# Encoder layers with dilated, windowed and latent attention branches

A Trainium2 kernel in raw Bass, and a series of changes to it. Each change is traced through the code, then its result is given.

Each engine runs its own program, a prologue followed by a `Fori` over `DEPTH` layers, and semaphore counts that grow with `L` order the engines. In the prologue SP loads the eight tiles of x into `y`, ACT and DVE normalise them, PE transposes them into PSUM, and GpSimd's queue copies x to `out_d`. In a layer SP streams weight pieces, ACT and DVE split operands into a high and a low fp16 part, PE multiplies the parts into PSUM, and GpSimd gates the results in `y`. At the layer's end SP brings the residual tiles from `out_d` into `xb`, DVE adds the new term, SP stores the sum, and the tiles are normalised for the next layer. The columns of `pp` serve in turn as `xb`, `prob`, `xn` and the latents.

## The inputs

The reference program's inputs, by name, type and shape:

~~~text
x: float32 [1, 1024, 1024]
positions: int32 [1, 1024]
pre_norm: float32 [2, 1024]
w_in: float32 [2, 1024, 2848]
q_a_norm: float32 [2, 256]
kv_a_norm: float32 [2, 128]
w_uq: float32 [2, 256, 576]
w_ukv: float32 [2, 128, 768]
sink: float32 [2, 6]
w_o: float32 [2, 1024, 1024]
post_norm: float32 [2, 1024]
~~~

## The kernel

This version passes the check below. Parts that the changes do not touch are left out, as marked.

~~~python
import math
from contextlib import ExitStack
import concourse.bass as bass
import numpy as np
from concourse import mybir
ALU = mybir.AluOpType
ACT = mybir.ActivationFunctionType
AXES = mybir.AxisListType
F32 = mybir.dt.float32
F16 = mybir.dt.float16
I32 = mybir.dt.int32
P = 128
EPS = 1e-6
HEAD = 64
A_HEADS, B_HEADS, B_KV, C_HEADS = 4, 6, 2, 6
GROUP = 3
ROPE, HALF_ROPE = 32, 16
C_QK = HEAD + ROPE
Q_LORA, KV_LORA = 256, 128
PATTERNS = ((128, 1), (512, 4), (2048, 16))
B_WINDOW = 128
THETA = 10000.0
N_ALIBI = A_HEADS + B_HEADS
FAR = 1e30
W_SCALE = 32.0
UP_SCALE = 16.0
def alibi_slopes():
    s = 2.0 ** (-8.0 * np.arange(1, N_ALIBI + 1) / N_ALIBI)
    return s[B_HEADS:], s[:B_HEADS]
def penalty_tables(seq):
    slopes_a, slopes_b = alibi_slopes()
    rows = np.arange(P)[:, None]
    dist = np.abs(np.arange(2 * seq - P)[None, :] - (seq - P) - rows)
    times = sum(((dist % d == 0) & (dist <= w // 2)).astype(np.int64) for w, d in PATTERNS)
    log = np.log(np.maximum(times, 1))
    a = np.stack([np.where(times > 0, s * dist - log, FAR) for s in slopes_a], axis=1)
    near = np.abs(np.arange(3 * P)[None, :] - P - rows)
    b = np.stack([np.where(near <= B_WINDOW, s * near, FAR) for s in slopes_b], axis=1)
    return a.astype(np.float32), b.astype(np.float32)
def rope_frequencies():
    return (THETA ** (-2.0 * np.arange(HALF_ROPE) / ROPE)).astype(np.float32)
def encoder_kernel(nc, x, positions, pre_norm, w_in, q_a_norm, kv_a_norm, w_uq, w_ukv, sink, w_o, post_norm,
                   table_a, table_b, freq, eye, out):
    DEPTH, D, D_IN = w_in.shape
    SEQ = x.shape[1]
    TILES = SEQ // P
    KT = D // P
    SPAN = 2 * SEQ - P
    A_W, B_W, C_W = A_HEADS * HEAD, B_HEADS * HEAD, C_HEADS * HEAD
    assert SEQ == 1024 and D == 1024 and TILES == KT == 8
    CUTS = [0, 512, 1024, 1536, 2048, 2464, 2848]
    CHUNKS = 6
    assert CUTS[-1] == D_IN
    GATE = {1: (A_W, A_W, 0), 3: (2 * HEAD, B_W, A_W), 5: (0, C_W, A_W + B_W)}
    GROUPS = 8
    PROJ = CHUNKS * GROUPS
    PIECES = [("in", c, h) for c in range(CHUNKS) for h in range(2)] + [("up", 6, 0)]
    PIECES += [("out", c, h) for c in (7, 8) for h in range(2)]
    NP = len(PIECES)
    FIRST_PIECE = {c: min(i for i, p in enumerate(PIECES) if p[1] == c) for c in range(9)}
    UQ = C_HEADS * C_QK
    UKV = C_HEADS * 2 * HEAD
    UP_COLS = 2 * UQ + UKV
    UNITS = [("A", t, h) for t in range(TILES) for h in range(A_HEADS)]
    UNITS += [("B", t, h) for t in range(TILES) for h in range(B_HEADS)]
    UNITS += [("C", t, h) for t in range(TILES) for h in range(C_HEADS)]
    NU = len(UNITS)
    FROM = {"A": 0, "B": TILES * A_HEADS, "C": TILES * (A_HEADS + B_HEADS)}
    UPTO = {"A": FROM["B"], "B": FROM["C"], "C": NU}
    def key_tiles(u):
        branch, t, _ = UNITS[u]
        return range(max(t - 1, 0), min(t + 2, TILES)) if branch == "B" else range(TILES)
    HALVES = []
    HALF_FROM = []
# ... lines 75 to 79 left out
    NH = len(HALVES)
    def heads_of(u):
        return A_HEADS if UNITS[u][0] == "A" else GROUP
    OUT_GROUPS = []
# ... lines 84 to 87 left out
    NG = len(OUT_GROUPS)
    GROUP_OF = {u + i: g for g, (u, n) in enumerate(OUT_GROUPS) for i in range(n)}
    B_GROUPS = [g for g, (u, n) in enumerate(OUT_GROUPS) if UNITS[u][0] == "B"]
    SPLITS = [4, 12, 20, 28]
    KV_STEPS = 3 * 2 + TILES
    with ExitStack() as ctx:
        def sb(name, cols, dt=F32):
            return ctx.enter_context(nc.sbuf_tensor(name, [P, cols], dt))
        def sem(name):
            return ctx.enter_context(nc.semaphore(name))
# ... lines 98 to 129 left out
        def zpart(start_bytes, shape, rows=P):
            n = int(np.prod(shape))
            v = zh[0:rows, start_bytes // 2:start_bytes // 2 + n]
            names = "abcd"[:len(shape)]
            return v.rearrange(f"p ({' '.join(names)}) -> p {' '.join(names)}",
                               **{k: s for k, s in zip(names[:-1], shape[:-1])})
# ... lines 136 to 142 left out
        v_b = zpart(20 * K1, [TILES, B_KV, 2 * HEAD])
        tab_b = z[:, 8192:8192 + B_HEADS * 3 * P].rearrange("p (h s) -> p h s", h=B_HEADS)
        q_c = [zpart(0, [C_HEADS, SEQ]), zpart(12 * K1, [C_HEADS, SEQ])]
        k_c = [zpart(24 * K1, [C_HEADS, SEQ]), zpart(36 * K1, [C_HEADS, SEQ])]
        v_c = zpart(48 * K1, [TILES, C_HEADS, 2 * HEAD])
        prob = [pp[:, 1024 * i:1024 * (i + 1)] for i in range(2)]
        turned_sb = [[pp[:, 2048 + 1024 * i + 512 * j:2048 + 1024 * i + 512 * (j + 1)].bitcast(F16)
                      .rearrange("p (b q) -> p b q", q=P) for j in range(2)] for i in range(2)]
        xb = prob
        xn = [pp[:, 2048 + 1024 * i:2048 + 1024 * (i + 1)] for i in range(2)]
        lat = [pp[:, 1536 * i:1536 * (i + 1)].bitcast(F16).rearrange("p (k s) -> p k s", k=3) for i in range(2)]
        LAT = Q_LORA + KV_LORA + ROPE
        lat_f = [pp[:, 3072 + LAT * i:3072 + LAT * (i + 1)] for i in range(2)]
        qf = [scratch[:, UQ * i:UQ * (i + 1)].rearrange("p (h d) -> p h d", h=C_HEADS) for i in range(2)]
        o_tmp = [scratch[:, 256 * i:256 * (i + 1)] for i in range(2)]
        o_sum = [scratch[:, 512 + 256 * i:512 + 256 * (i + 1)] for i in range(2)]
        junk = scratch[:, 0:D]
        cos_v = cos[:, :].rearrange("p (t f) -> p t f", t=TILES)
        sin_v = sin[:, :].rearrange("p (t f) -> p t f", t=TILES)
        stat_v = stat[:, :].rearrange("p (k t) -> p k t", t=TILES)
        lat_stat_v = lat_stat[:, :].rearrange("p (k t c) -> p k t c", k=3, t=TILES)
        ps = ctx.enter_context(nc.psum_tensor("ps", [P, 8, 512], F32))
        def pair(b):
            return ps[:, b:b + 2, :]
        const_loaded = sem("const_loaded")
        piece_loaded = [sem("piece_loaded_even"), sem("piece_loaded_odd")]
        piece_hi, piece_lo = sem("piece_hi"), sem("piece_lo")
        gains_loaded, next_gain_loaded = sem("gains_loaded"), sem("next_gain_loaded")
        table_a_loaded, table_b_loaded = sem("table_a_loaded"), sem("table_b_loaded")
        first_x_loaded = [sem(f"first_x_loaded_{t}") for t in range(TILES)]
        x_copied = sem("x_copied")
        x_loaded = [sem("x_loaded_even"), sem("x_loaded_odd")]
        x_stored = [sem("x_stored_even"), sem("x_stored_odd")]
        rope_loaded = sem("rope_loaded")
        EACH = TILES // 2
        setup, carried = sem("setup"), sem("carried")
        angle, trig_step = sem("angle"), sem("trig_step")
        trig = sem("trig")
        pre_sq, pre_root, pre_inv = sem("pre_sq"), sem("pre_root"), sem("pre_inv")
        xn_done, x_turned, hT_hi_done, hT_done = sem("xn_done"), sem("x_turned"), sem("hT_hi_done"), sem("hT_done")
        proj_done, proj_act, proj_dve = sem("proj_done"), sem("proj_act"), sem("proj_dve")
        k_lo_done = sem("k_lo_done")
        gate_one, gate_inv = sem("gate_one"), sem("gate_inv")
# ... lines 186 to 203 left out
        x_d = x.rearrange("b (t p) d -> (b t) p d", p=P)
        out_d = out.rearrange("b (t p) d -> (b t) p d", p=P)
        w_in_d = w_in.rearrange("l (k p) n -> l p k n", p=P)
        w_o_d = w_o.rearrange("l (k p) n -> l p k n", p=P)
        w_uq_d = w_uq.rearrange("l (k p) n -> l p k n", p=P)
        def one(t, L):
            return t[bass.ds(L, 1)]
        def piece_shape(i):
            kind, c, h = PIECES[i]
            cols = CUTS[c + 1] - CUTS[c] if kind == "in" else 512
            return kind, c, h, cols
        def staged(i):
            kind, c, h, cols = piece_shape(i)
            if kind == "up":
                return stage[i % 2][:, 0:UP_COLS]
            return stage[i % 2][:, 0:4 * cols].rearrange("p (k n) -> p k n", k=4)
        LOADS = [sum(3 if p[0] == "up" else 1 for p in PIECES[i::2]) for i in range(2)]
        def loads_upto(i):
            return sum(3 if p[0] == "up" else 1 for p in PIECES[i % 2:i + 1:2])
        def split_of(i, parts):
            kind, c, h, cols = piece_shape(i)
            if kind == "up":
                return parts[c % 2][:, 0:UP_COLS]
            return parts[c % 2].rearrange("p (k n) -> p k n", k=KT)[:, 4 * h:4 * h + 4, 0:cols]
        def weights(c):
            return [w[c % 2].rearrange("p (k n) -> p k n", k=KT) for w in (w_hi_of, w_lo_of)]
        def carry(eng):
            eng.sem_inc(carried, 1)
        @block.sync
        def _(sp):
            for t in range(TILES):
                sp.dma_start(y[:, t, :], x_d[t]).then_inc(first_x_loaded[t], 16)
                if t == 0:
                    sp.dma_start(g_pre[:, :], pre_norm[0:1, :].broadcast_to([P, D])).then_inc(const_loaded, 16)
                    sp.dma_start(ident[:, :], eye).then_inc(const_loaded, 16)
            sp.dma_start(cos[:, :].rearrange("p (t f) -> p t f", t=TILES)[:, 0, :],
                         freq[0:1, :].broadcast_to([P, HALF_ROPE])).then_inc(rope_loaded, 16)
            sp.dma_start(sinks[:, :], sink.rearrange("l h -> (l h)").unsqueeze(0)
                         .broadcast_to([P, DEPTH * B_HEADS])).then_inc(rope_loaded, 16)
            sp.dma_start(low[:, 0:TILES].bitcast(I32), positions).then_inc(rope_loaded, 16)
            with sp.Fori(0, DEPTH) as L:
                def load_piece(i):
                    kind, c, h, cols = piece_shape(i)
                    n = L * NP + max(i, 1)
                    sp.wait_ge(piece_hi, n)
                    carry(sp)
                    sp.wait_ge(piece_lo, n)
                    carry(sp)
                    loaded = piece_loaded[i % 2]
                    if kind == "in":
                        sp.dma_start(staged(i), one(w_in_d, L)[0][:, 4 * h:4 * h + 4, CUTS[c]:CUTS[c + 1]]
                                     ).then_inc(loaded, 16)
                    elif kind == "out":
                        sp.dma_start(staged(i), one(w_o_d, L)[0][:, 4 * h:4 * h + 4, 512 * (c - 7):512 * (c - 6)]
                                     ).then_inc(loaded, 16)
                    else:
                        sp.dma_start(stage[i % 2][:, 0:2 * UQ].rearrange("p (k n) -> p k n", k=2),
                                     one(w_uq_d, L)[0]).then_inc(loaded, 16)
                        for part in range(2):
                            sp.dma_start(stage[i % 2][:, 2 * UQ + C_W * part:2 * UQ + C_W * (part + 1)]
                                         .rearrange("p (h d) -> p h d", d=HEAD),
                                         one(w_ukv, L)[0].rearrange("p (h c d) -> p c h d", c=2, d=HEAD)[:, part]
                                         ).then_inc(loaded, 16)
                load_piece(0)
                load_piece(1)
                sp.dma_start(tab_a, table_a).then_inc(table_a_loaded, 16)
                sp.dma_start(g_lat[:, 0:Q_LORA], one(q_a_norm, L)[0].unsqueeze(0).broadcast_to([P, Q_LORA])
                             ).then_inc(gains_loaded, 16)
                sp.dma_start(g_lat[:, Q_LORA:], one(kv_a_norm, L)[0].unsqueeze(0).broadcast_to([P, KV_LORA])
                             ).then_inc(gains_loaded, 16)
                sp.dma_start(g_post[:, :], one(post_norm, L)[0].unsqueeze(0).broadcast_to([P, D])
                             ).then_inc(gains_loaded, 16)
                for i in range(2, 8):
                    load_piece(i)
                sp.wait_ge(xn_done, TILES * L + TILES)
                carry(sp)
                sp.dma_start(g_pre[:, :], one(pre_norm[1:DEPTH + 1, :], L)[0].unsqueeze(0).broadcast_to([P, D])
                             ).then_inc(next_gain_loaded, 16)
                sp.wait_ge(low_done, L * NU + UPTO["A"])
                carry(sp)
                sp.dma_start(tab_b, table_b).then_inc(table_b_loaded, 16)
                for i in range(8, NP):
                    load_piece(i)
                sp.wait_ge(prob_turned, L * NH + NH)
                carry(sp)
                sp.wait_ge(pv_done, L * NU + NU)
                carry(sp)
                sp.wait_ge(x_copied, 16)
                carry(sp)
                for t in range(TILES):
                    if t >= 2:
                        sp.wait_ge(x_stored[t % 2], 16 * (EACH * L + t // 2))
                        carry(sp)
                        sp.wait_ge(xn_done, TILES * (L + 1) + t - 1)
                        carry(sp)
                    sp.dma_start(xb[t % 2], out_d[t]).then_inc(x_loaded[t % 2], 16)
                    if t >= 1:
                        sp.wait_ge(x_summed, TILES * L + t)
                        carry(sp)
                        sp.dma_start(out_d[t - 1], xb[(t - 1) % 2]).then_inc(x_stored[(t - 1) % 2], 16)
                sp.wait_ge(x_summed, TILES * L + TILES)
                carry(sp)
                sp.dma_start(out_d[TILES - 1], xb[(TILES - 1) % 2]).then_inc(x_stored[(TILES - 1) % 2], 16)
                for parity in range(2):
                    sp.wait_ge(x_stored[parity], 16 * EACH * (L + 1))
                    carry(sp)
                sp.wait_ge(xn_done, TILES * (L + 2))
                carry(sp)
            for parity in range(2):
                sp.wait_ge(x_stored[parity], 16 * EACH * DEPTH)
        @block.gpsimd
        def _(pool):
            pool.wait_ge(xn_done, TILES)
            pool.dma_start(out_d, x_d).then_inc(x_copied, 16)
            with pool.Fori(0, DEPTH) as L:
                def gates(c):
                    frm, width, to = GATE[c]
                    for g in range(GROUPS):
                        pool.wait_ge(proj_act, L * PROJ + GROUPS * c + g + 1)
                        carry(pool)
                        nc.gpsimd.tensor_scalar(y[:, g, to:to + width], y[:, g, to:to + width], 1.0, None,
                                                ALU.add).then_inc(gate_one, 1)
                def branch(name, base):
                    for g, (u0, n) in enumerate(OUT_GROUPS):
                        if UNITS[u0][0] != name:
                            continue
                        _, t, h0 = UNITS[u0]
                        cols = y[:, t, base + HEAD * h0:base + HEAD * (h0 + n)]
                        yv = cols.rearrange("p (h d) -> p h d", h=n)
                        pool.wait_ge(o_summed, L * NG + g + 1)
                        nc.gpsimd.tensor_tensor(cols, o_sum[g % 2][:, 0:HEAD * n], cols, ALU.mult
                                                ).then_inc(y_gated, 1)
                        pool.wait_ge(y_gated, L * NG + g + 1)
                        pool.wait_ge(mass_inv, L * NG + g + 1)
                        nc.gpsimd.tensor_tensor(yv, yv, inverse[:, 4 * (g % 2):4 * (g % 2) + n].unsqueeze(2)
                                                .broadcast_to([P, n, HEAD]), ALU.mult).then_inc(y_done, 1)
                gates(1)
                branch("A", 0)
                gates(3)
                branch("B", A_W)
                gates(5)
                branch("C", A_W + B_W)
        @block.scalar
        def _(act):
            act.wait_ge(setup, 1)
            def square_norm(n, src, t):
                nc.scalar.activation(junk, src, ACT.Square, accum_out=stat_v[:, 0, t:t + 1]).then_inc(pre_sq, 1)
                act.wait_ge(pre_sq, n + 1)
                nc.scalar.activation(stat_v[:, 1, t:t + 1], stat_v[:, 0, t:t + 1], ACT.Sqrt, bias=eps_col[:, 0:1],
                                     scale=1.0 / D).then_inc(pre_root, 1)
            def high_of_h(n, t):
                act.wait_ge(x_turned, n + 1)
                nc.scalar.copy(hT_hi[:, :, P * t:P * (t + 1)], pair(4).rearrange("p b (k q) -> p (b k) q", q=P)
                               ).then_inc(hT_hi_done, 1)
            for t in range(TILES):
                act.wait_ge(first_x_loaded[t], 16)
                if t >= 1:
                    act.wait_ge(pre_sq, t)
                square_norm(t, y[:, t, :], t)
                if t >= 1:
                    high_of_h(t - 1, t - 1)
            high_of_h(TILES - 1, TILES - 1)
            act.wait_ge(angle, 1)
            nc.scalar.activation(sin[:, :], low[:, 0:TILES * HALF_ROPE], ACT.Sin).then_inc(trig, 1)
            nc.scalar.activation(cos[:, :], mass[:, 0:TILES * HALF_ROPE], ACT.Sin).then_inc(trig, 1)
            act.wait_ge(trig, 2)
            nc.scalar.copy(eps_col[:, 0:1], eps_col[:, 0:1]).then_inc(piece_hi, 1)
            with act.Fori(0, DEPTH) as L:
                def split(i):
                    kind = PIECES[i][0]
                    act.wait_ge(piece_loaded[i % 2], 16 * (L * LOADS[i % 2] + loads_upto(i)))
                    nc.scalar.activation(split_of(i, w_hi_of), staged(i), ACT.Copy,
                                         scale=UP_SCALE if kind == "up" else W_SCALE).then_inc(piece_hi, 1)
                def project(c):
                    for g in range(GROUPS):
                        G = GROUPS * c + g
                        src = ps[:, G % 4, :]
                        act.wait_ge(proj_done, L * PROJ + G + 1)
                        if c in (0, 2):
                            s, j = divmod(g, 4)
# ... lines 384 to 395 left out
                        elif c == 4:
                            for k, (a, b) in enumerate(((0, Q_LORA), (Q_LORA, Q_LORA + KV_LORA))):
                                if k == 1 or g >= 1:
                                    act.wait_ge(lat_sq, L * 2 * TILES + 2 * g + k)
                                last = nc.scalar.activation(junk[:, a:b], src[:, a:b], ACT.Square,
                                                            scale=1.0 / (W_SCALE * math.sqrt(b - a)),
                                                            accum_out=lat_stat_v[:, 0, g, k:k + 1])
                                last.then_inc(lat_sq, 1)
                            act.wait_ge(lat_sq, L * 2 * TILES + 2 * g + 2)
                            nc.scalar.activation(lat_stat_v[:, 1, g, :], lat_stat_v[:, 0, g, :], ACT.Sqrt,
                                                 bias=eps_col[:, 0:1]).then_inc(proj_act, 1)
# ... lines 407 to 422 left out
                def latents_high(t):
                    act.wait_ge(lat_turned, L * TILES + t + 1)
                    tok = slice(P * t, P * (t + 1))
                    src = ps[:, 4 + t % 2, :].rearrange("p (k q) -> p k q", q=P)
                    nc.scalar.copy(lat[0][:, :, tok], src[:, 0:3, :])
                    nc.scalar.copy(k_c[0][HEAD:C_QK, 0, tok], src[0:ROPE, 3, :]).then_inc(lat_hi, 1)
                def up():
                    for m in range(KV_STEPS):
                        src = ps[:, 6 + m % 2, :]
                        act.wait_ge(kv_done, L * KV_STEPS + m + 1)
                        if m < 6:
                            for e in range(2):
# ... lines 435 to 442 left out
                    def high_of_q(t):
                        act.wait_ge(uq_turned, L * TILES + t + 1)
                        src = pair(4).rearrange("p b (k q) -> p (b k) q", q=P)
                        nc.scalar.copy(q_c[0][0:C_QK, :, P * t:P * (t + 1)], src[0:C_QK, 0:C_HEADS, :]
                                       ).then_inc(uq_hi, 1)
                    for t in range(TILES):
                        act.wait_ge(uq_done, L * TILES + t + 1)
                        if t >= 2:
                            act.wait_ge(uq_turned, L * TILES + t - 1)
                        nc.scalar.activation(qf[t % 2].rearrange("p (b h) d -> p b (h d)", b=2),
                                             pair(2 * (t % 2))[:, :, 0:UQ // 2], ACT.Copy,
# ... lines 454 to 457 left out
                def exponentials(u):
                    branch = UNITS[u][0]
                    w = P * len(key_tiles(u))
                    act.wait_ge(low_done, L * NU + u + 1)
                    if branch == "C":
                        act.wait_ge(prob_turned, L * NH + HALF_FROM[u - 1])
                        src = pair(2 * (u % 2)).rearrange("p b n -> p (b n)")
                    else:
                        src = prob[u % 2][:, 0:w]
                    nc.scalar.activation(prob[u % 2][:, 0:w], src, ACT.Exp, scale=-1.0, bias=low[:, u:u + 1],
                                         accum_out=mass[:, u:u + 1]).then_inc(exp_done, 1)
                def high_of_prob(u):
                    for k in range(HALF_FROM[u], HALF_FROM[u + 1]):
                        _, half, tiles = HALVES[k]
                        act.wait_ge(prob_turned, L * NH + k + 1)
                        if half == 0 and u - 2 >= FROM[UNITS[u][0]]:
                            act.wait_ge(pv_done, L * NU + u - 1)
                        n = len(tiles)
                        nc.scalar.copy(turned_sb[u % 2][0][:, 4 * half:4 * half + n, :],
                                       ps[:, 4 + k % 2, 0:P * n].rearrange("p (b q) -> p b q", q=P)
                                       ).then_inc(prob_hi, 1)
                def group_out(g):
                    u0, n = OUT_GROUPS[g]
                    if g in B_GROUPS:
                        i = B_GROUPS.index(g)
                        act.wait_ge(sink_shifted, L * len(B_GROUPS) + i + 1)
                        nc.scalar.activation(sunk[:, GROUP * (g % 2):GROUP * (g % 2 + 1)],
                                             shift[:, GROUP * (g % 2):GROUP * (g % 2 + 1)], ACT.Exp
                                             ).then_inc(sink_exp, 1)
                    act.wait_ge(pv_done, L * NU + u0 + n)
                    if g >= 2:
                        act.wait_ge(o_summed, L * NG + g - 1)
                    nc.scalar.copy(o_tmp[g % 2][:, 0:HEAD * n].rearrange("p (h d) -> p h d", h=n),
                                   ps[:, 6 + g % 2, 0:P * n].rearrange("p (h d) -> p h d", h=n)[:, :, HEAD:]
                                   ).then_inc(o_copied, 1)
                def attend(branch):
                    first, last = FROM[branch], UPTO[branch]
                    exponentials(first)
                    for i in range(first, last):
                        high_of_prob(i)
                        if i + 1 < last:
                            exponentials(i + 1)
                        if branch == "C" and i - first in SPLITS:
                            split(FIRST_PIECE[7] + SPLITS.index(i - first))
                        for g, (u0, n) in enumerate(OUT_GROUPS):
                            if u0 + n - 1 == i - 2 and i - 2 >= first:
                                group_out(g)
                    for g, (u0, n) in enumerate(OUT_GROUPS):
                        if last - 2 <= u0 + n - 1 < last:
                            group_out(g)
                def finish():
                    def high_of_y(t):
                        act.wait_ge(y_turned, L * TILES + t + 1)
                        nc.scalar.activation(hT_hi[:, :, P * t:P * (t + 1)],
                                             pair(6).rearrange("p b (k q) -> p (b k) q", q=P), ACT.Copy,
                                             scale=1.0 / W_SCALE).then_inc(yT_hi_done, 1)
                    high_of_y(0)
                    for t in range(TILES):
                        if t + 1 < TILES:
                            high_of_y(t + 1)
                        act.wait_ge(out_done, L * TILES + t + 1)
                        act.wait_ge(pre_sq, TILES * (L + 1) + t)
                        nc.scalar.activation(junk.rearrange("p (b n) -> p b n", b=2), pair(2 * (t % 2)), ACT.Square,
                                             scale=1.0 / W_SCALE, accum_out=stat_v[:, 3, t:t + 1]
                                             ).then_inc(post_sq, 1)
                        act.wait_ge(post_sq, L * TILES + t + 1)
                        nc.scalar.activation(stat_v[:, 4, t:t + 1], stat_v[:, 3, t:t + 1], ACT.Sqrt,
                                             bias=eps_col[:, 0:1], scale=1.0 / D).then_inc(post_root, 1)
                        if t >= 1:
                            high_of_h(TILES * (L + 1) + t - 1, t - 1)
                        act.wait_ge(x_summed, TILES * L + t + 1)
                        square_norm(TILES * (L + 1) + t, xb[t % 2], t)
                    high_of_h(TILES * (L + 1) + TILES - 1, TILES - 1)
# ... lines 531 to 544 left out
        def _(dve):
            nc.vector.memset(eps_col[:, :], EPS).then_inc(setup, 1)
            def normalise(n, src, t):
                dve.wait_ge(pre_root, n + 1)
                nc.vector.reciprocal(stat_v[:, 2, t:t + 1], stat_v[:, 1, t:t + 1]).then_inc(pre_inv, 1)
                dve.wait_ge(pre_inv, n + 1)
                if not isinstance(n, int) or n >= 2:
                    dve.wait_ge(x_turned, n - 1)
                nc.vector.scalar_tensor_tensor(out=xn[t % 2], in0=src, scalar=stat_v[:, 2, t:t + 1], in1=g_pre[:, :],
                                               op0=ALU.mult, op1=ALU.mult).then_inc(xn_done, 1)
            def low_of_h(n, t):
                dve.wait_ge(hT_hi_done, n + 1)
                nc.vector.tensor_tensor(hT_lo[:, :, P * t:P * (t + 1)],
                                        pair(4).rearrange("p b (k q) -> p (b k) q", q=P),
                                        hT_hi[:, :, P * t:P * (t + 1)], ALU.subtract).then_inc(hT_done, 1)
            dve.wait_ge(const_loaded, 32)
            for t in range(TILES):
                normalise(t, y[:, t, :], t)
                if t >= 1:
                    low_of_h(t - 1, t - 1)
            low_of_h(TILES - 1, TILES - 1)
            step = [0]
            def then(ins):
                step[0] += 1
                ins.then_inc(trig_step, 1)
                dve.wait_ge(trig_step, step[0])
            dve.wait_ge(rope_loaded, 16 * 3)
            R = TILES * HALF_ROPE
            posf = stat[:, 0:TILES]
            then(nc.vector.tensor_copy(posf, low[:, 0:TILES].bitcast(I32)))
            ang, turns, rest = (pp[:, R * i:R * (i + 1)] for i in range(3))
            then(nc.vector.tensor_tensor(ang.rearrange("p (t f) -> p t f", t=TILES),
                                         posf.unsqueeze(2).broadcast_to([P, TILES, HALF_ROPE]),
                                         cos_v[:, 0:1, :].broadcast_to([P, TILES, HALF_ROPE]), ALU.mult))
            ROUND = 1.5 * 2.0 ** 23
            PARTS = []
            left = 2.0 * math.pi
            for bits in (9, 12):
                e = 2.0 ** (bits - 1 - math.floor(math.log2(left)))
                PARTS.append(math.floor(left * e) / e)
                left -= PARTS[-1]
            PARTS.append(float(np.float32(left)))
            for target, quarter in ((low, 0.0), (mass, 0.25)):
                then(nc.vector.tensor_scalar(turns, ang, 1.0 / (2.0 * math.pi), quarter, ALU.mult, ALU.add))
                then(nc.vector.tensor_scalar(turns, turns, ROUND, None, ALU.add))
                then(nc.vector.tensor_scalar(turns, turns, ROUND, None, ALU.subtract))
                src = ang
                for part in PARTS:
                    then(nc.vector.scalar_tensor_tensor(out=rest, in0=turns, scalar=-part, in1=src,
                                                        op0=ALU.mult, op1=ALU.add))
                    src = rest
                if quarter:
                    then(nc.vector.tensor_scalar(rest, rest, math.pi / 2, None, ALU.add))
                then(nc.vector.tensor_scalar(target[:, 0:R], rest, 3.1415925, -3.1415925, ALU.min, ALU.max))
            nc.vector.memset(shift[:, :], 0.0).then_inc(angle, 1)
            nc.vector.memset(sunk[:, :], 0.0).then_inc(piece_lo, 1)
            with dve.Fori(0, DEPTH) as L:
                def split(i):
                    kind = PIECES[i][0]
                    dve.wait_ge(piece_hi, L * NP + i + 2)
                    nc.vector.scalar_tensor_tensor(out=split_of(i, w_lo_of), in0=staged(i),
                                                   scalar=UP_SCALE if kind == "up" else W_SCALE,
                                                   in1=split_of(i, w_hi_of), op0=ALU.mult, op1=ALU.subtract
                                                   ).then_inc(piece_lo, 1)
                def low_part(dst, src, scale, high):
                    return nc.vector.scalar_tensor_tensor(out=dst, in0=src, scalar=scale, in1=high, op0=ALU.mult,
                                                          op1=ALU.subtract)
                def project(c):
                    for g in range(GROUPS):
                        G = GROUPS * c + g
# ... lines 615 to 682 left out
                def latents_low(t):
                    dve.wait_ge(lat_hi, L * TILES + t + 1)
                    tok = slice(P * t, P * (t + 1))
                    src = ps[:, 4 + t % 2, :].rearrange("p (k q) -> p k q", q=P)
                    nc.vector.tensor_tensor(lat[1][:, :, tok], src[:, 0:3, :], lat[0][:, :, tok], ALU.subtract)
                    nc.vector.tensor_tensor(k_c[1][HEAD:C_QK, 0, tok], src[0:ROPE, 3, :], k_c[0][HEAD:C_QK, 0, tok],
                                            ALU.subtract).then_inc(lat_lo, 1)
# ... lines 690 to 710 left out
                    def low_of_q(t):
                        dve.wait_ge(uq_hi, L * TILES + t + 1)
                        src = pair(4).rearrange("p b (k q) -> p (b k) q", q=P)
                        tok = slice(P * t, P * (t + 1))
                        nc.vector.tensor_tensor(q_c[1][0:C_QK, :, tok], src[0:C_QK, 0:C_HEADS, :],
                                                q_c[0][0:C_QK, :, tok], ALU.subtract).then_inc(uq_lo, 1)
# ... lines 717 to 735 left out
                def lowest(u):
# ... lines 737 to 741 left out
                    if branch == "C":
                        nc.vector.tensor_reduce(low[:, u:u + 1], src, AXES.X, ALU.min).then_inc(low_done, 1)
                        return
                    if u - 2 >= FROM[branch]:
# ... lines 746 to 753 left out
                    nc.vector.tensor_tensor_reduce(out=prob[u % 2][:, 0:w], in0=src, in1=table, scale=1.0,
                                                   scalar=first, op0=ALU.add, op1=ALU.min,
                                                   accum_out=low[:, u:u + 1]).then_inc(low_done, 1)
                def low_of_prob(u):
                    for k in range(HALF_FROM[u], HALF_FROM[u + 1]):
                        _, half, tiles = HALVES[k]
                        n = len(tiles)
                        dve.wait_ge(prob_hi, L * NH + k + 1)
                        nc.vector.tensor_tensor(turned_sb[u % 2][1][:, 4 * half:4 * half + n, :],
                                                ps[:, 4 + k % 2, 0:P * n].rearrange("p (b q) -> p b q", q=P),
                                                turned_sb[u % 2][0][:, 4 * half:4 * half + n, :], ALU.subtract
                                                ).then_inc(prob_lo, 1)
# ... lines 766 to 784 left out
                def group_out(g):
                    u0, n = OUT_GROUPS[g]
                    group_mass(g)
                    dve.wait_ge(o_copied, L * NG + g + 1)
                    nc.vector.tensor_tensor(o_sum[g % 2][:, 0:HEAD * n].rearrange("p (h d) -> p h d", h=n),
                                            ps[:, 6 + g % 2, 0:P * n].rearrange("p (h d) -> p h d", h=n)[:, :, 0:HEAD],
                                            o_tmp[g % 2][:, 0:HEAD * n].rearrange("p (h d) -> p h d", h=n), ALU.add
                                            ).then_inc(o_summed, 1)
# ... lines 793 to 808 left out
                def finish():
                    def low_of_y(t):
                        dve.wait_ge(yT_hi_done, L * TILES + t + 1)
                        low_part(hT_lo[:, :, P * t:P * (t + 1)], pair(6).rearrange("p b (k q) -> p (b k) q", q=P),
                                 1.0 / W_SCALE, hT_hi[:, :, P * t:P * (t + 1)]).then_inc(yT_done, 1)
                    dve.wait_ge(next_gain_loaded, 16 * (L + 1))
                    low_of_y(0)
                    for t in range(TILES):
                        if t + 1 < TILES:
                            low_of_y(t + 1)
                        dve.wait_ge(post_root, L * TILES + t + 1)
                        nc.vector.reciprocal(stat_v[:, 5, t:t + 1], stat_v[:, 4, t:t + 1]).then_inc(post_inv, 1)
                        dve.wait_ge(post_inv, L * TILES + t + 1)
                        if t == 0:
                            dve.wait_ge(pv_done, L * NU + NU)
                        else:
                            dve.wait_ge(x_turned, TILES * (L + 1) + t - 1)
                        nc.vector.scalar_tensor_tensor(out=xn[t % 2].rearrange("p (b n) -> p b n", b=2),
                                                       in0=pair(2 * (t % 2)), scalar=stat_v[:, 5, t:t + 1],
                                                       in1=g_post[:, :].rearrange("p (b n) -> p b n", b=2),
                                                       op0=ALU.mult, op1=ALU.mult).then_inc(post_done, 1)
                        dve.wait_ge(post_done, L * TILES + t + 1)
                        dve.wait_ge(x_loaded[t % 2], 16 * (EACH * L + t // 2 + 1))
                        nc.vector.tensor_tensor(xb[t % 2], xb[t % 2], xn[t % 2], ALU.add).then_inc(x_summed, 1)
                        if t >= 1:
                            low_of_h(TILES * (L + 1) + t - 1, t - 1)
                        dve.wait_ge(x_summed, TILES * L + t + 1)
                        normalise(TILES * (L + 1) + t, xb[t % 2], t)
                    low_of_h(TILES * (L + 1) + TILES - 1, TILES - 1)
                split(0)
                split(1)
                dve.wait_ge(gains_loaded, 48 * (L + 1))
                nc.vector.tensor_scalar(g_lat[:, :], g_lat[:, :], 1.0 / W_SCALE, None, ALU.mult
                                        ).then_inc(gains_scaled, 1)
                nc.vector.tensor_scalar(g_post[:, :], g_post[:, :], 1.0 / W_SCALE, None, ALU.mult
                                        ).then_inc(gains_scaled, 1)
                now = sinks[:, :].rearrange("p (l h) -> p l h", h=B_HEADS)[:, bass.ds(L, 1), :]
                nc.vector.tensor_scalar(sink_now[:, :].unsqueeze(1), now, 1.0, None, ALU.mult).then_inc(sinks_negated, 1)
                nc.vector.tensor_scalar(neg_sink[:, :].unsqueeze(1), now, -1.0, None, ALU.mult
                                        ).then_inc(sinks_negated, 1)
                dve.wait_ge(gains_scaled, 2 * (L + 1))
# ... lines 850 to 864 left out
        def _(pe):
            def turn_x(n, t):
                pe.wait_ge(xn_done, n + 1)
                if not isinstance(n, int) or n >= 1:
                    pe.wait_ge(hT_done, n)
                for k in range(KT):
                    last = nc.tensor.transpose(ps[:, 4 + k // 4, P * (k % 4):P * (k % 4 + 1)],
                                               xn[t % 2][:, P * k:P * (k + 1)], ident[:, :])
                last.then_inc(x_turned, 1)
            pe.wait_ge(const_loaded, 32)
            for t in range(TILES):
                turn_x(t, t)
            with pe.Fori(0, DEPTH) as L:
                def project(c):
                    n = CUTS[c + 1] - CUTS[c]
                    hi, lo = weights(c)
                    for g in range(GROUPS):
                        G = GROUPS * c + g
# ... lines 883 to 918 left out
                def three(dst, a, b, first, last):
                    for m, (p, q) in enumerate(((a[0], b[0]), (a[0], b[1]), (a[1], b[0]))):
                        ins = nc.tensor.matmul(dst, p, q, start=(first and m == 0), stop=(last and m == 2))
                    return ins
# ... lines 923 to 945 left out
                    def turn_q(t):
                        pe.wait_ge(uq_roped, L * TILES + t + 1)
                        if t >= 1:
                            pe.wait_ge(uq_lo, L * TILES + t)
                        for h in range(C_HEADS):
                            last = nc.tensor.transpose(ps[0:C_QK, 4 + h // 4, P * (h % 4):P * (h % 4 + 1)],
                                                       qf[t % 2][:, h, :], ident[:, :])
                        last.then_inc(uq_turned, 1)
# ... lines 954 to 1008 left out
                        def high_terms():
                            return nc.tensor.matmul(dst, hi[:, b, :], v[:, kt, vh, :], start=(b == 0),
                                                    stop=(b == len(tiles) - 1), skip_group_check=True)
                        def low_term():
                            nc.tensor.matmul(dst[:, 0:HEAD], lo[:, b, :], v[:, kt, vh, 0:HEAD], start=False,
                                             stop=False, skip_group_check=True)
# ... lines 1015 to 1035 left out
                    def turn_y(t):
                        if t == 0:
                            pe.wait_ge(y_done, L * NG + NG)
                        else:
                            pe.wait_ge(yT_done, L * TILES + t)
                        for k in range(KT):
                            last = nc.tensor.transpose(ps[:, 6 + k // 4, P * (k % 4):P * (k % 4 + 1)],
                                                       y[:, t, P * k:P * (k + 1)], ident[:, :])
                        last.then_inc(y_turned, 1)
# ... lines 1045 to 1078 left out
_INS = ["x", "positions", "pre_norm", "w_in", "q_a_norm", "kv_a_norm", "w_uq", "w_ukv", "sink", "w_o", "post_norm"]
def kernel(**inputs):
# ... lines 1081 to 1091 left out
    for name, a in data.items():
        arrays[f"in_{name}_dram"] = a
        args.append(nc.dram_tensor(f"in_{name}_dram", a.shape, mybir.dt.from_np(a.dtype), kind="ExternalInput").ap())
    args.append(nc.dram_tensor("out_0_dram", data["x"].shape, F32, kind="ExternalOutput").ap())
# ... lines 1096 to 1099 left out
~~~

## The check

Each version is built for the chip and then run in the instruction-level simulator with its race detector on. The run must end, and the outputs must be finite and agree with the reference within bounds. A version can fail by a data race (a PSUM bank conflict among them), a semaphore race, a deadlock, NaN or inf, wrong values, a read of memory that it has not written, or a refusal by the build. The simulator fills memory that was never written with NaN and refuses most reads of bytes that still belong to an earlier tile.

## Change 1, to the kernel above

~~~diff
--- before.py
+++ after.py
@@ -169,8 +169,6 @@
         piece_hi, piece_lo = sem("piece_hi"), sem("piece_lo")
         gains_loaded, next_gain_loaded = sem("gains_loaded"), sem("next_gain_loaded")
         table_a_loaded, table_b_loaded = sem("table_a_loaded"), sem("table_b_loaded")
-        first_x_loaded = [sem(f"first_x_loaded_{t}") for t in range(TILES)]
-        x_copied = sem("x_copied")
         x_loaded = [sem("x_loaded_even"), sem("x_loaded_odd")]
         x_stored = [sem("x_stored_even"), sem("x_stored_odd")]
         rope_loaded = sem("rope_loaded")
@@ -231,16 +229,21 @@
             eng.sem_inc(carried, 1)
         @block.sync
         def _(sp):
+            sp.dma_start(ident[:, :], eye).then_inc(const_loaded, 16)
+            sp.dma_start(g_pre[:, :], pre_norm[0:1, :].broadcast_to([P, D])).then_inc(const_loaded, 16)
             for t in range(TILES):
-                sp.dma_start(y[:, t, :], x_d[t]).then_inc(first_x_loaded[t], 16)
+                if t >= 2:
+                    sp.wait_ge(x_stored[t % 2], 16 * (t // 2))
+                    sp.wait_ge(xn_done, t - 1)
+                sp.dma_start(xb[t % 2], x_d[t]).then_inc(x_loaded[t % 2], 16)
+                sp.wait_ge(x_loaded[t % 2], 16 * (t // 2 + 1))
+                sp.dma_start(out_d[t], xb[t % 2]).then_inc(x_stored[t % 2], 16)
                 if t == 0:
-                    sp.dma_start(g_pre[:, :], pre_norm[0:1, :].broadcast_to([P, D])).then_inc(const_loaded, 16)
-                    sp.dma_start(ident[:, :], eye).then_inc(const_loaded, 16)
-            sp.dma_start(cos[:, :].rearrange("p (t f) -> p t f", t=TILES)[:, 0, :],
-                         freq[0:1, :].broadcast_to([P, HALF_ROPE])).then_inc(rope_loaded, 16)
-            sp.dma_start(sinks[:, :], sink.rearrange("l h -> (l h)").unsqueeze(0)
-                         .broadcast_to([P, DEPTH * B_HEADS])).then_inc(rope_loaded, 16)
-            sp.dma_start(low[:, 0:TILES].bitcast(I32), positions).then_inc(rope_loaded, 16)
+                    sp.dma_start(cos[:, :].rearrange("p (t f) -> p t f", t=TILES)[:, 0, :],
+                                 freq[0:1, :].broadcast_to([P, HALF_ROPE])).then_inc(rope_loaded, 16)
+                    sp.dma_start(sinks[:, :], sink.rearrange("l h -> (l h)").unsqueeze(0)
+                                 .broadcast_to([P, DEPTH * B_HEADS])).then_inc(rope_loaded, 16)
+                    sp.dma_start(low[:, 0:TILES].bitcast(I32), positions).then_inc(rope_loaded, 16)
             with sp.Fori(0, DEPTH) as L:
                 def load_piece(i):
                     kind, c, h, cols = piece_shape(i)
@@ -288,11 +291,12 @@
                 carry(sp)
                 sp.wait_ge(pv_done, L * NU + NU)
                 carry(sp)
-                sp.wait_ge(x_copied, 16)
-                carry(sp)
+                for parity in range(2):
+                    sp.wait_ge(x_stored[parity], 16 * EACH * (L + 1))
+                    carry(sp)
                 for t in range(TILES):
                     if t >= 2:
-                        sp.wait_ge(x_stored[t % 2], 16 * (EACH * L + t // 2))
+                        sp.wait_ge(x_stored[t % 2], 16 * (EACH * (L + 1) + t // 2))
                         carry(sp)
                         sp.wait_ge(xn_done, TILES * (L + 1) + t - 1)
                         carry(sp)
@@ -310,11 +314,9 @@
                 sp.wait_ge(xn_done, TILES * (L + 2))
                 carry(sp)
             for parity in range(2):
-                sp.wait_ge(x_stored[parity], 16 * EACH * DEPTH)
+                sp.wait_ge(x_stored[parity], 16 * EACH * (DEPTH + 1))
         @block.gpsimd
         def _(pool):
-            pool.wait_ge(xn_done, TILES)
-            pool.dma_start(out_d, x_d).then_inc(x_copied, 16)
             with pool.Fori(0, DEPTH) as L:
                 def gates(c):
                     frm, width, to = GATE[c]
@@ -356,10 +358,10 @@
                 nc.scalar.copy(hT_hi[:, :, P * t:P * (t + 1)], pair(4).rearrange("p b (k q) -> p (b k) q", q=P)
                                ).then_inc(hT_hi_done, 1)
             for t in range(TILES):
-                act.wait_ge(first_x_loaded[t], 16)
+                act.wait_ge(x_loaded[t % 2], 16 * (t // 2 + 1))
                 if t >= 1:
                     act.wait_ge(pre_sq, t)
-                square_norm(t, y[:, t, :], t)
+                square_norm(t, xb[t % 2], t)
                 if t >= 1:
                     high_of_h(t - 1, t - 1)
             high_of_h(TILES - 1, TILES - 1)
@@ -559,7 +561,7 @@
                                         hT_hi[:, :, P * t:P * (t + 1)], ALU.subtract).then_inc(hT_done, 1)
             dve.wait_ge(const_loaded, 32)
             for t in range(TILES):
-                normalise(t, y[:, t, :], t)
+                normalise(t, xb[t % 2], t)
                 if t >= 1:
                     low_of_h(t - 1, t - 1)
             low_of_h(TILES - 1, TILES - 1)
@@ -572,7 +574,8 @@
             R = TILES * HALF_ROPE
             posf = stat[:, 0:TILES]
             then(nc.vector.tensor_copy(posf, low[:, 0:TILES].bitcast(I32)))
-            ang, turns, rest = (pp[:, R * i:R * (i + 1)] for i in range(3))
+            ang = y_sb[:, 0:R]
+            turns, rest = y_sb[:, R:2 * R], y_sb[:, 2 * R:3 * R]
             then(nc.vector.tensor_tensor(ang.rearrange("p (t f) -> p t f", t=TILES),
                                          posf.unsqueeze(2).broadcast_to([P, TILES, HALF_ROPE]),
                                          cos_v[:, 0:1, :].broadcast_to([P, TILES, HALF_ROPE]), ALU.mult))
@@ -828,7 +831,7 @@
                                                        in1=g_post[:, :].rearrange("p (b n) -> p b n", b=2),
                                                        op0=ALU.mult, op1=ALU.mult).then_inc(post_done, 1)
                         dve.wait_ge(post_done, L * TILES + t + 1)
-                        dve.wait_ge(x_loaded[t % 2], 16 * (EACH * L + t // 2 + 1))
+                        dve.wait_ge(x_loaded[t % 2], 16 * (EACH * (L + 1) + t // 2 + 1))
                         nc.vector.tensor_tensor(xb[t % 2], xb[t % 2], xn[t % 2], ALU.add).then_inc(x_summed, 1)
                         if t >= 1:
                             low_of_h(TILES * (L + 1) + t - 1, t - 1)
~~~

The change brings the first x tiles in through `xb` and stores them to `out_d` from there, drops `first_x_loaded` and `x_copied`, shifts several `x_loaded` and `x_stored` counts, and moves the angle scratch to `y_sb`. Two things are to be checked: whether every `x_stored` and `x_loaded` threshold counts the prologue's transfers, and whether each `xb` buffer is rewritten only after its readers finish.

The prologue makes four loads and four stores per parity, which adds 64 to each `x_loaded` and `x_stored`; every layer adds 64 more. So `16 * (EACH * (L + 1) + t // 2 + 1)` stands for the layer's own load of tile `t`, and SP's `16 * (EACH * (L + 1) + t // 2)` for its store of tile `t - 2`. The wait before a layer's loads, 64 * (L + 1), covers all earlier stores. The unshifted one at the layer's end is already met and blocks nothing.

SP reloads `xb[t % 2]` in the prologue after store `t - 2` and `xn_done` at `t - 1`; that `normalise` waited for `pre_root`, which follows ACT's square.

The last two stores may still run as `prob` comes to reuse the columns. Those stores and the next weight pieces span 128 partitions, so all 16 engines. The Trainium skill (DMA: Bandwidth & Descriptors) states that in one queue of an engine a completed later descriptor implies earlier ones have finished reading. DVE's `split(0)` waits through `piece_hi` for such a piece first.

Verdict: it passes the check.

Result: the version passed the check.

## Change 2, on top of change 1

~~~diff
--- before.py
+++ after.py
@@ -169,6 +169,8 @@
         piece_hi, piece_lo = sem("piece_hi"), sem("piece_lo")
         gains_loaded, next_gain_loaded = sem("gains_loaded"), sem("next_gain_loaded")
         table_a_loaded, table_b_loaded = sem("table_a_loaded"), sem("table_b_loaded")
+        first_x_loaded = [sem(f"first_x_loaded_{t}") for t in range(TILES)]
+        x_copied = sem("x_copied")
         x_loaded = [sem("x_loaded_even"), sem("x_loaded_odd")]
         x_stored = [sem("x_stored_even"), sem("x_stored_odd")]
         rope_loaded = sem("rope_loaded")
@@ -309,7 +311,7 @@
                 carry(sp)
                 sp.dma_start(out_d[TILES - 1], xb[(TILES - 1) % 2]).then_inc(x_stored[(TILES - 1) % 2], 16)
                 for parity in range(2):
-                    sp.wait_ge(x_stored[parity], 16 * EACH * (L + 1))
+                    sp.wait_ge(x_stored[parity], 16 * EACH * (L + 2))
                     carry(sp)
                 sp.wait_ge(xn_done, TILES * (L + 2))
                 carry(sp)
~~~

The change raises the `x_stored` wait at the end of each layer from `16 * EACH * (L + 1)` to `16 * EACH * (L + 2)` and declares `first_x_loaded` and `x_copied` again without using them. Two things are to be checked: whether the stores issued by the end of layer `L` bring each `x_stored` to that count, and whether the added semaphores leave the others' waits and increments unaffected.

The prologue stores tiles 0 to 7 from `xb`, four on each `x_stored`, which gives 64. A pass of the `Fori` stores tiles 0 to 6 under `if t >= 1` and tile 7 after the inner loop, again four per parity. At the end of layer `L` each semaphore is due 64 * (L + 2), exactly the new threshold; for `L` = 0 that is 128.

SP has issued all of these stores before it reaches the wait, each of the layer's behind its own `x_summed` wait. The Trainium skill (DMA: Bandwidth & Descriptors) states that DMA engines do not wait on semaphores, so the count arrives without anything behind the wait. The next pass asks for the same number before its loads, and the last pass matches `16 * EACH * (DEPTH + 1)`.

The declarations add eight `first_x_loaded` semaphores and one `x_copied`. They are the same nine that the printed kernel lists there. Waits and increments name semaphore objects, and the prologue's transfers carry `x_loaded[t % 2]` and `x_stored[t % 2]`. The nine stay at zero with nobody waiting on them.

Verdict: it passes the check.

Result: the version passed the check.

## Change 3, to the kernel above

~~~diff
--- before.py
+++ after.py
@@ -305,7 +305,7 @@
                 carry(sp)
                 sp.dma_start(out_d[TILES - 1], xb[(TILES - 1) % 2]).then_inc(x_stored[(TILES - 1) % 2], 16)
                 for parity in range(2):
-                    sp.wait_ge(x_stored[parity], 16 * EACH * (L + 1))
+                    sp.wait_ge(x_stored[parity], 16 * EACH * (L + 2))
                     carry(sp)
                 sp.wait_ge(xn_done, TILES * (L + 2))
                 carry(sp)
~~~

The change raises the `x_stored` wait at the end of each layer from `16 * EACH * (L + 1)` to `16 * EACH * (L + 2)` and alters nothing else. Two things are to be checked: whether the in-loop wait at `t >= 2` and the final wait after the loop count `x_stored` from the same base, and whether the stores issued by that point bring each semaphore to the new threshold.

The in-loop wait is `16 * (EACH * L + t // 2)`; in layer 0 at `t` = 2 it asks for 16, the store of tile 0. The wait after the loop is `16 * EACH * DEPTH`. Both count from zero, with `EACH` = 4 stores of each parity per layer. The edited wait asks for 64 * (L + 2), one layer more than that base.

The prologue loads x into `y`, and `out_d` is first filled by GpSimd's DMA, which raises `x_copied`. So `x_stored[0]` enters layer 0 at 0. SP stores tiles 0, 2, 4 and 6 at `t` = 1, 3, 5 and 7, which brings it to 4 * 16 = 64. The wait, with parity 0 first, needs 128.

The next store that raises `x_stored[0]` is SP's own in pass 1, behind this wait, so SP waits on itself. Its `load_piece(0)` for pass 1 is never issued. ACT's `split(0)` of that pass stays on `piece_loaded[0]`, and DVE's `split(0)` stays on `piece_hi` at 17 + 2 = 19, which that ACT split would supply.

Verdict: it deadlocks.

Result: the version deadlocked.

~~~text
DeadlockException: Deadlock detected!
simulate(): machine quiescent with 31 timeline(s) still parked — deadlock:
  core 0 I-12911: parked on DeviceAcquire { device: Engine { engine: Activation, component: WAIT_STAGE }, role: OTHER, parts: DeviceParts { mask: 65535, mode: 0 } }
  core 0 I-3454: parked on SemWait { wait: SyncWait { sync_type: semaphore, id: 103, ant_name: Some("piece_hi"), wait_mode: sem_ge_reg, wait_value: None, wait_reg: Some("DVE_tmp_3451") }, receive_overhead_ns: 7 }
  core 0 I-3456: parked on DeviceAcquire { device: Engine { engine: DVE, component: WAIT_STAGE }, role: OTHER, parts: DeviceParts { mask: 65535, mode: 0 } }
[cut]
~~~

## Change 4, to the kernel above

~~~diff
--- before.py
+++ after.py
@@ -572,7 +572,8 @@
             R = TILES * HALF_ROPE
             posf = stat[:, 0:TILES]
             then(nc.vector.tensor_copy(posf, low[:, 0:TILES].bitcast(I32)))
-            ang, turns, rest = (pp[:, R * i:R * (i + 1)] for i in range(3))
+            ang = y_sb[:, 0:R]
+            turns, rest = y_sb[:, R:2 * R], y_sb[:, 2 * R:3 * R]
             then(nc.vector.tensor_tensor(ang.rearrange("p (t f) -> p t f", t=TILES),
                                          posf.unsqueeze(2).broadcast_to([P, TILES, HALF_ROPE]),
                                          cos_v[:, 0:1, :].broadcast_to([P, TILES, HALF_ROPE]), ALU.mult))
@@ -828,7 +829,7 @@
                                                        in1=g_post[:, :].rearrange("p (b n) -> p b n", b=2),
                                                        op0=ALU.mult, op1=ALU.mult).then_inc(post_done, 1)
                         dve.wait_ge(post_done, L * TILES + t + 1)
-                        dve.wait_ge(x_loaded[t % 2], 16 * (EACH * L + t // 2 + 1))
+                        dve.wait_ge(x_loaded[t % 2], 16 * (EACH * (L + 1) + t // 2 + 1))
                         nc.vector.tensor_tensor(xb[t % 2], xb[t % 2], xn[t % 2], ALU.add).then_inc(x_summed, 1)
                         if t >= 1:
                             low_of_h(TILES * (L + 1) + t - 1, t - 1)
~~~

The change moves the angle scratch `ang`, `turns` and `rest` from `pp` to `y_sb` and raises the `x_loaded` wait in `finish` by `EACH` loads. Two things are to be checked: whether all reads of the x tile in those `y_sb` columns are over before `ang` is written, and whether the loads issued by then bring `x_loaded[t % 2]` to the count `finish` awaits.

`R` is 8 * 16 = 128, so the scratch takes `y_sb` columns 0 to 383. The x tiles in `y` are read by ACT's `square_norm` and DVE's `normalise`. Before `ang`, DVE runs `low_of_h(TILES - 1, TILES - 1)`, which waits for `hT_hi_done` at 8; that needs `x_turned` at 8, which needs `xn_done` at 8. Each `normalise` waited for ACT's root of the same tile. Both readers are done with every tile, so the move is safe.

The prologue loads of x raise `first_x_loaded[t]`, not `x_loaded`, so `x_loaded[0]` starts layer 0 at 0. SP loads tile 0 into `xb[0]`, which makes it 16. At `t` = 1 SP loads tile 1 into `xb[1]` and then waits for `x_summed` at 1.

DVE in `finish` at `L` = 0, `t` = 0 waits for `x_loaded[0]` at 16 * (4 + 0 + 1) = 80 before the addition that raises `x_summed`. SP issues the next even load, tile 2, only after that addition. DVE waits for SP and SP for DVE, and ACT stops at its own `x_summed` wait.

Verdict: it deadlocks.

Result: the version deadlocked.

~~~text
DeadlockException: Deadlock detected!
simulate(): machine quiescent with 8 timeline(s) still parked — deadlock:
  Core 0: DVE waits for SP, SP waits for DVE.
  The program has branches, so an instruction said to be still to come may never run.
  Core 0: DVE is stuck at I-6111 (TensorTensor, kernel.py:833): x_loaded_even (Sem118) is 16 and must be >= 80. SP I-311 (DMACopy, kernel.py:299) adds 16 on each pass of its loop, and SP is stuck in that loop at I-316; 3 more instructions would add to it.
  Core 0: SP is stuck at I-316 (EventSemaphore, just before kernel.py:303): x_summed (Sem185) is 0 and must be >= 1. DVE I-6111 (TensorTensor, kernel.py:833) would add 1, but DVE is stuck at it; 7 more instructions would add to it.
[cut]
~~~

## Change 5, on top of change 2

~~~diff
--- before.py
+++ after.py
@@ -169,8 +169,6 @@
         piece_hi, piece_lo = sem("piece_hi"), sem("piece_lo")
         gains_loaded, next_gain_loaded = sem("gains_loaded"), sem("next_gain_loaded")
         table_a_loaded, table_b_loaded = sem("table_a_loaded"), sem("table_b_loaded")
-        first_x_loaded = [sem(f"first_x_loaded_{t}") for t in range(TILES)]
-        x_copied = sem("x_copied")
         x_loaded = [sem("x_loaded_even"), sem("x_loaded_odd")]
         x_stored = [sem("x_stored_even"), sem("x_stored_odd")]
         rope_loaded = sem("rope_loaded")
@@ -576,8 +574,7 @@
             R = TILES * HALF_ROPE
             posf = stat[:, 0:TILES]
             then(nc.vector.tensor_copy(posf, low[:, 0:TILES].bitcast(I32)))
-            ang = y_sb[:, 0:R]
-            turns, rest = y_sb[:, R:2 * R], y_sb[:, 2 * R:3 * R]
+            ang, turns, rest = (pp[:, R * i:R * (i + 1)] for i in range(3))
             then(nc.vector.tensor_tensor(ang.rearrange("p (t f) -> p t f", t=TILES),
                                          posf.unsqueeze(2).broadcast_to([P, TILES, HALF_ROPE]),
                                          cos_v[:, 0:1, :].broadcast_to([P, TILES, HALF_ROPE]), ALU.mult))
~~~

The change moves the angle scratch `ang`, `turns` and `rest` from `y_sb` back to the first columns of `pp`, and removes the unused `first_x_loaded` and `x_copied`. Two things are to be checked: whether `square_norm` and `normalise` have finished with `xb[0]` before `ang` is written, and whether the prologue's last store from `xb[0]` to `out_d` has finished reading by then.

`R` is 128, so `ang`, `turns` and `rest` cover `pp` columns 0 to 383, inside `xb[0]`, whose last prologue tile is 6. ACT's square of tile 6 precedes its `pre_root`, and `normalise` waits for that. DVE then reaches `low_of_h(TILES - 1, TILES - 1)`, which waits for `hT_hi_done` at 8; that follows `x_turned` at 8 and so `xn_done` at 8. Both readers have completed before `ang` is written.

SP issues the store of tile 6 from `xb[0]` and then, at `t` = 7, the load of tile 7 on the same queue. Both cover 128 partitions, so both use all 16 engines. The Trainium skill (DMA: Bandwidth & Descriptors) states that within one queue of an engine a completed later descriptor implies that an earlier one has finished reading.

ACT waits for `x_loaded[1]` at 64, which is tile 7 landed, before `square_norm(7, ...)`, and DVE's `normalise` of tile 7 waits for the `pre_root` that follows. So the store of tile 6 has read `xb[0]` by then. The store of tile 7 reads columns 1024 to 2047, which the scratch does not touch.

Verdict: it passes the check.

Result: the version passed the check.
